# Start-up of the hybrid layer reworked: the a_v and c_v projections share one GEMM, with a new weight layout, load and split order, and prefetch schedule

A Trainium2 kernel in Tile, reviewed for correctness before it was run.

## The reference

~~~python
import math
import jax
import jax.numpy as jnp
from jax import lax
import numpy as np
D_MODEL = 1024
BATCH = 1
SEQ = 256
DEPTH = 1
D_A = D_MODEL // 2
GMLP_GROUPS = 4
GMLP_CHUNK = 128
D_B = D_MODEL // 2
CONV_WIDTH = 31
HEAD_DIM = 64
N_HEADS = D_MODEL // 128
D_C = N_HEADS * HEAD_DIM
MOBA_BLOCK = 256
MOBA_TOPK = 3
Q_CHUNK = 128
N_BRANCH = 3
D_BRANCH = 512
W_IN_COLS = 3 * D_A + 3 * D_B + 4 * D_C + N_BRANCH * D_MODEL
ALPHA = (2 * DEPTH) ** 0.25
BETA = (8 * DEPTH) ** -0.25
LN_EPS = 1e-5
kernel_name = "hybrid_gmlp_conformer_moba_deepnorm"
def layer_norm(x, g, b):
    xf = x.astype(jnp.float32)
    mu = jnp.mean(xf, axis=-1, keepdims=True)
    var = jnp.mean(jnp.square(xf - mu), axis=-1, keepdims=True)
    y = (xf - mu) * lax.rsqrt(var + LN_EPS)
    return (y * g + b).astype(x.dtype)
def gmlp_spatial(v, sg_w, sg_b):
    B, S, _ = v.shape
    nc = S // GMLP_CHUNK
    cg = D_A // GMLP_GROUPS
    mask = jnp.tril(jnp.ones((GMLP_CHUNK, GMLP_CHUNK), dtype=bool))
    wm = jnp.where(mask[None], sg_w, jnp.zeros_like(sg_w))
    vc = v.reshape(B, nc, GMLP_CHUNK, GMLP_GROUPS, cg)
    z = jnp.einsum('gts,bnsgc->bntgc', wm, vc) + sg_b.T[None, None, :, :, None]
    return z.reshape(B, S, D_A)
def causal_depthwise_conv(x, w, b):
    C = x.shape[-1]
    y = lax.conv_general_dilated(
        x, w[:, None, :], window_strides=(1,), padding=[(CONV_WIDTH - 1, 0)],
        dimension_numbers=('NWC', 'WIO', 'NWC'), feature_group_count=C)
    return y + b
def moba_attention(q, k, v):
    B, S, H, Dh = q.shape
    nb = -(-S // MOBA_BLOCK)
    pad = nb * MOBA_BLOCK - S
    topk = min(MOBA_TOPK, nb)
    q = q.transpose(0, 2, 1, 3)
    k = jnp.pad(k.transpose(0, 2, 1, 3), ((0, 0), (0, 0), (0, pad), (0, 0)))
    v = jnp.pad(v.transpose(0, 2, 1, 3), ((0, 0), (0, 0), (0, pad), (0, 0)))
    kb = k.reshape(B, H, nb, MOBA_BLOCK, Dh)
    vb = v.reshape(B, H, nb, MOBA_BLOCK, Dh)
    kmean = jnp.mean(kb.astype(jnp.float32), axis=3)
    gate = jnp.einsum('bhsd,bhnd->bhsn', q.astype(jnp.float32), kmean)
    q_blk = jnp.arange(S) // MOBA_BLOCK
    past = jnp.arange(nb)[None, :] < q_blk[:, None]
    gate = jnp.where(past[None, None], gate, -jnp.inf)
    _, sel = lax.top_k(gate, topk)
    nq = S // Q_CHUNK
    q_c = q.reshape(B, H, nq, Q_CHUNK, Dh).transpose(2, 0, 1, 3, 4)
    sel_c = sel.reshape(B, H, nq, Q_CHUNK, topk).transpose(2, 0, 1, 3, 4)
    slopes = 2.0 ** (-(jnp.arange(1, H + 1, dtype=jnp.float32) * 8.0 / H))
    scale = Dh ** -0.5
    bi = jnp.arange(B)[:, None, None, None]
    hi = jnp.arange(H)[None, :, None, None]
    kpos = jnp.arange(MOBA_BLOCK)
    def one_chunk(args):
        qc, selc, c = args
        t = c * Q_CHUNK + jnp.arange(Q_CHUNK)
        blk = (c * Q_CHUNK) // MOBA_BLOCK
        kg = kb[bi, hi, selc]
        vg = vb[bi, hi, selc]
        lp = jnp.einsum('bhqd,bhqnkd->bhqnk', qc, kg).astype(jnp.float32) * scale
        spos = selc[..., None] * MOBA_BLOCK + kpos
        dist_p = (t[None, None, :, None, None] - spos).astype(jnp.float32)
        lp = lp - slopes[None, :, None, None, None] * dist_p
        valid = (jnp.arange(topk) < blk)[None, None, None, :, None]
        lp = jnp.where(valid, lp, -jnp.inf).reshape(B, H, Q_CHUNK, topk * MOBA_BLOCK)
        ko = lax.dynamic_index_in_dim(kb, blk, axis=2, keepdims=False)
        vo = lax.dynamic_index_in_dim(vb, blk, axis=2, keepdims=False)
        lo = jnp.einsum('bhqd,bhkd->bhqk', qc, ko).astype(jnp.float32) * scale
        dist_o = t[:, None] - (blk * MOBA_BLOCK + kpos)[None, :]
        lo = jnp.where(dist_o[None, None] >= 0,
                       lo - slopes[None, :, None, None] * dist_o.astype(jnp.float32)[None, None],
                       -jnp.inf)
        p = jax.nn.softmax(jnp.concatenate([lp, lo], axis=-1), axis=-1).astype(vb.dtype)
        out = jnp.einsum('bhqn,bhqnd->bhqd', p[..., :topk * MOBA_BLOCK],
                         vg.reshape(B, H, Q_CHUNK, topk * MOBA_BLOCK, Dh))
        out = out + jnp.einsum('bhqk,bhkd->bhqd', p[..., topk * MOBA_BLOCK:], vo)
        return out
    out = lax.map(one_chunk, (q_c, sel_c, jnp.arange(nq)))
    return out.transpose(1, 0, 3, 2, 4).reshape(B, S, H * Dh)
def hybrid_layer(x, w_in, sg_w, sg_b, v_ln_g, v_ln_b, conv_w, conv_b, cv_ln_g, cv_ln_b,
                 w_branch, w_out, ln_g, ln_b):
    B, S, D = x.shape
    h = x @ w_in
    cuts = np.cumsum([D_A, D_A, D_A, D_B, D_B, D_B, D_C, D_C, D_C, D_C])
    (a_u, a_v, a_g, b_val, b_glu, b_g, c_q, c_k, c_v, c_g, merge) = jnp.split(h, cuts, axis=-1)
    y_a = a_u * gmlp_spatial(layer_norm(a_v, v_ln_g, v_ln_b), sg_w, sg_b)
    y_a = y_a * jax.nn.silu(a_g)
    glu = b_val * jax.nn.sigmoid(b_glu)
    cv = jax.nn.silu(layer_norm(causal_depthwise_conv(glu, conv_w, conv_b), cv_ln_g, cv_ln_b))
    y_b = cv * jax.nn.silu(b_g)
    att = moba_attention(c_q.reshape(B, S, N_HEADS, HEAD_DIM),
                         c_k.reshape(B, S, N_HEADS, HEAD_DIM),
                         c_v.reshape(B, S, N_HEADS, HEAD_DIM))
    y_c = att * jax.nn.silu(c_g)
    ys = jnp.stack([y_a, y_b, y_c], axis=2)
    branch = jnp.einsum('bsnc,ncd->bsnd', ys, w_branch)
    gates = jax.nn.sigmoid(merge.reshape(B, S, N_BRANCH, D))
    mixed = jnp.sum(gates * branch, axis=2)
    out = mixed @ w_out
    return layer_norm(ALPHA * x + out, ln_g, ln_b)
def setup_inputs(seed: int = 0) -> dict:
    key = jax.random.key(seed)
    ks = jax.random.split(key, 16)
    f32 = jnp.float32
    cg_t = GMLP_CHUNK
    return {
        "x": jax.random.normal(ks[0], (BATCH, SEQ, D_MODEL), f32),
        "w_in": jax.random.normal(ks[1], (DEPTH, D_MODEL, W_IN_COLS), f32) * D_MODEL ** -0.5,
        "sg_w": jax.random.normal(ks[2], (DEPTH, GMLP_GROUPS, cg_t, cg_t), f32) * cg_t ** -0.5,
        "sg_b": 1.0 + 0.01 * jax.random.normal(ks[3], (DEPTH, GMLP_GROUPS, cg_t), f32),
        "v_ln_g": 1.0 + 0.02 * jax.random.normal(ks[4], (DEPTH, D_A), f32),
        "v_ln_b": 0.02 * jax.random.normal(ks[5], (DEPTH, D_A), f32),
        "conv_w": jax.random.normal(ks[6], (DEPTH, CONV_WIDTH, D_B), f32) * CONV_WIDTH ** -0.5,
        "conv_b": 0.02 * jax.random.normal(ks[7], (DEPTH, D_B), f32),
        "cv_ln_g": 1.0 + 0.02 * jax.random.normal(ks[8], (DEPTH, D_B), f32),
        "cv_ln_b": 0.02 * jax.random.normal(ks[9], (DEPTH, D_B), f32),
        "w_branch": jax.random.normal(ks[10], (DEPTH, N_BRANCH, D_BRANCH, D_MODEL), f32) * (D_BRANCH ** -0.5) * BETA,
        "w_out": jax.random.normal(ks[11], (DEPTH, D_MODEL, D_MODEL), f32) * (D_MODEL ** -0.5) * BETA,
        "ln_g": 1.0 + 0.02 * jax.random.normal(ks[12], (DEPTH, D_MODEL), f32),
        "ln_b": 0.02 * jax.random.normal(ks[13], (DEPTH, D_MODEL), f32),
    }
def reference(x, w_in, sg_w, sg_b, v_ln_g, v_ln_b, conv_w, conv_b, cv_ln_g, cv_ln_b,
              w_branch, w_out, ln_g, ln_b):
    for l in range(DEPTH):
        x = hybrid_layer(x, w_in[l], sg_w[l], sg_b[l], v_ln_g[l], v_ln_b[l], conv_w[l], conv_b[l],
                         cv_ln_g[l], cv_ln_b[l], w_branch[l], w_out[l], ln_g[l], ln_b[l])
    return x
_first_inputs = setup_inputs
def setup_inputs(seed=0):
    import zlib
    import numpy as np
    out = dict(_first_inputs(seed))
    spreads = {}
    factors = {'sg_b': 8.0,
     'v_ln_g': 8.0,
     'v_ln_b': 8.0,
     'conv_b': 8.0,
     'cv_ln_g': 8.0,
     'cv_ln_b': 8.0,
     'ln_g': 2.886,
     'ln_b': 2.747}
    for name, (base, spread) in spreads.items():
        noise = np.random.default_rng([zlib.crc32(name.encode()), seed]).standard_normal(out[name].shape)
        drawn = base * np.exp(spread * noise) if base else spread * noise
        out[name] = jnp.asarray(drawn.astype(out[name].dtype))
    for name, factor in factors.items():
        out[name] = (out[name] * factor).astype(out[name].dtype)
    return out
_narrow_inputs = setup_inputs
def setup_inputs(seed=0):
    out = dict(_narrow_inputs(seed))
    wider = {'sg_b': 12.0,
     'v_ln_g': 9.47,
     'v_ln_b': 8.46,
     'cv_ln_g': 8.6,
     'cv_ln_b': 8.63,
     'ln_g': 3.24,
     'ln_b': 3.25}
    for name, times in wider.items():
        mean = out[name].mean()
        out[name] = (mean + times * (out[name] - mean)).astype(out[name].dtype)
    return out
_drawn_inputs = setup_inputs
def setup_inputs(seed=0):
    import zlib
    import numpy as np
    out = dict(_drawn_inputs(seed))
    spreads = {}
    factors = {}
    for name, (base, spread) in spreads.items():
        noise = np.random.default_rng([zlib.crc32(name.encode()), seed]).standard_normal(out[name].shape)
        drawn = base * np.exp(spread * noise) if base else spread * noise
        out[name] = jnp.asarray(drawn.astype(out[name].dtype))
    for name, factor in factors.items():
        out[name] = (out[name] * factor).astype(out[name].dtype)
    return out
~~~

## The kernel before

This version passed the check below.

~~~python
from contextlib import ExitStack
import concourse.bass as bass
import concourse.tile as tile
from concourse import mybir
from concourse.masks import make_identity
from concourse._compat import with_exitstack
F32 = mybir.dt.float32
F32R = mybir.dt.float32r
BF16 = mybir.dt.bfloat16
AF = mybir.ActivationFunctionType
ALU = mybir.AluOpType
AX = mybir.AxisListType
P = 128
S = 256
D = 1024
KD = D // P
DA = 512
G = 4
H = 8
HD = 64
TAPS = 31
NCH = 4
EPS = 1e-5
ALPHA = 2.0 ** 0.25
BIG = 3.0e38
DIST = 384
WARM = 14
STORES = ((0, 448), (448, 800), (800, 1024))
CONV = 3
SPLITS = {2: 4, 3: 4, 4: 2, 38: 2, 39: 2, 40: 4, 41: 4}
A_U, A_V, A_G, B_VAL, B_GLU, B_G, C_Q, C_K, C_V, C_G, MERGE = [DA * i for i in range(11)]
PLAN = [
    ("tok", "a_v", A_V), ("ch", "c_q", C_Q), ("ch", "c_k", C_K), ("ch", "b_glu", B_GLU),
    ("ch", "b_val", B_VAL), ("tok", "c_v", C_V), ("tok", "a_u", A_U), ("tok", "a_g", A_G),
    ("ch", "c_g", C_G), ("ch", "b_g", B_G),
    ("tok", "m0a", MERGE), ("tok", "m0b", MERGE + 512), ("br", "br0", 0),
    ("tok", "m2a", MERGE + 2 * D), ("tok", "m2b", MERGE + 2 * D + 512), ("br", "br2", 2),
    ("tok", "m1a", MERGE + D), ("tok", "m1b", MERGE + D + 512), ("br", "br1", 1),
    ("out", "out", 0), ("out", "out", 512),
]
NW = 2 * len(PLAN)
def lay_out_weights(np, w_in, w_branch, w_out):
    parts = []
    for kind, _, c in PLAN:
        for half in range(2):
            if kind == "tok":
                a = w_in[512 * half:512 * (half + 1), c:c + 512].reshape(4, P, 1, 512)
            elif kind == "ch":
                a = w_in[:, c + 256 * half:c + 256 * (half + 1)].reshape(8, P, 2, P)
            elif kind == "br":
                a = w_branch[c][:, 512 * half:512 * (half + 1)].reshape(4, P, 1, 512)
            else:
                a = w_out[512 * half:512 * (half + 1), c:c + 512].reshape(4, P, 1, 512)
            parts.append(a.transpose(1, 2, 0, 3).reshape(P, 2048))
    return np.stack(parts)
@with_exitstack
def hybrid_kernel(ctx: ExitStack, tc: tile.TileContext, xt, x, wts, sgw, chan, rows, out):
    nc = tc.nc
    const = ctx.enter_context(tc.tile_pool(name="const", bufs=1))
    wp = ctx.enter_context(tc.tile_pool(name="wp", bufs=4))
    big = ctx.enter_context(tc.tile_pool(name="big", bufs=17))
    work = ctx.enter_context(tc.tile_pool(name="work", bufs=2))
    mm_ps = ctx.enter_context(tc.tile_pool(name="mm_ps", bufs=4, space=bass.MemoryType.PSUM))
    aux_ps = ctx.enter_context(tc.tile_pool(name="aux_ps", bufs=4, space=bass.MemoryType.PSUM))
    def one(shape, name, dt=F32):
        return const.tile(shape, dt, name=name)
    def four(shape, name, dt=F32):
        return big.tile([P, *shape], dt, name=name, tag="four")
    def steps(n, pieces):
        return [slice(n // pieces * i, n // pieces * (i + 1)) for i in range(pieces)]
    def split(hi, lo, src):
        nc.scalar.copy(hi, src)
        nc.vector.tensor_tensor(lo, src, hi.bitcast(F32), op=ALU.subtract)
    def mm3(o, s, m, start, stop):
        nc.tensor.matmul(o, s[0], m[0], start=start, stop=False)
        nc.tensor.matmul(o, s[0], m[1], start=False, stop=False)
        nc.tensor.matmul(o, s[1], m[0], start=False, stop=stop)
    xh = [four([4, S], f"xh{n}", F32R) for n in range(2)]
    xl = [four([4, S], f"xl{n}", F32R) for n in range(2)]
    raws, his, los = {}, {}, {}
    def load(i, pieces=1):
        raws[i] = wp.tile([P, 2048], F32, name="raw", bufs=5)
        for w in steps(2048, pieces):
            nc.sync.dma_start(raws[i][:, w], wts[i][:, w])
    def split_w(i, pieces=1):
        his[i] = wp.tile([P, 2048], F32R, name="hi")
        los[i] = wp.tile([P, 2048], F32R, name="lo")
        for w in steps(2048, pieces):
            split(his[i][:, w], los[i][:, w], raws[i][:, w])
    idle = one([P, S], "idle", BF16)
    nc.vector.memset(idle, 0.0)
    spare = aux_ps.tile([P, 512], F32, name="aux")
    for _ in range(WARM):
        nc.tensor.matmul(spare[:, 0:S], idle[:, 0:P], idle, start=True, stop=True)
    xr = [four([4, S], f"xr{n}") for n in range(2)]
    for i in range(2):
        raws[i] = wp.tile([P, 2048], F32, name="raw", bufs=5)
        his[i] = wp.tile([P, 2048], F32R, name="hi")
        los[i] = wp.tile([P, 2048], F32R, name="lo")
    for k in range(KD):
        q, kk = divmod(k, 4)
        nc.sync.dma_start(xr[q][:, kk], xt[:, k])
        for n in steps(512, 2 if k == 0 else 1):
            w = slice(512 * kk + n.start, 512 * kk + n.stop)
            nc.sync.dma_start(raws[q][:, w], wts[q][:, w])
    load(2, 2)
    for k in range(KD):
        q, kk = divmod(k, 4)
        with tc.manual_schedule(engines={mybir.EngineType.Activation, mybir.EngineType.DVE}):
            split(xh[q][:, kk], xl[q][:, kk], xr[q][:, kk])
            for n in steps(512, 2 if k == 0 else 1):
                w = slice(512 * kk + n.start, 512 * kk + n.stop)
                split(his[q][:, w], los[q][:, w], raws[q][:, w])
    load(3, 2)
    ident = one([P, P], "ident")
    make_identity(nc, ident)
    ch = one([P, NCH, TAPS + 4], "ch")
    sg_raw = one([P, G, P], "sg_raw")
    vec = four([2, DA], "vec")
    vg, vb = vec[:, 0], vec[:, 1]
    nhalf = one([P, 2], "nhalf")
    nc.gpsimd.memset(nhalf, -0.5)
    ones = one([P, P], "ones")
    nc.gpsimd.memset(ones, 1.0 / DA)
    dist = one([P, DIST], "dist")
    nc.gpsimd.iota(dist[:, 0:P], pattern=[[-1, P]], base=0, channel_multiplier=1,
                   allow_small_or_imprecise_dtypes=True)
    nc.gpsimd.iota(dist[:, P:], pattern=[[-1, S]], base=P, channel_multiplier=1,
                   allow_small_or_imprecise_dtypes=True)
    nc.gpsimd.affine_select(out=dist[:, 0:P], in_=dist[:, 0:P], compare_op=ALU.is_ge, fill=BIG,
                            base=0, pattern=[[-1, P]], channel_multiplier=1)
    nc.gpsimd.affine_select(out=dist[:, P:], in_=dist[:, P:], compare_op=ALU.is_ge, fill=BIG,
                            base=P, pattern=[[-1, S]], channel_multiplier=1)
    glu = one([P, NCH, TAPS - 1 + S], "glu")
    nc.gpsimd.memset(glu[:, :, 0:TAPS - 1], 0.0)
    def load_vec():
        nc.sync.dma_start(vec.rearrange("p a d -> p (a d)"), rows[0:1024].partition_broadcast(P))
    def more_loads():
        nc.sync.dma_start(ch, chan)
        nc.sync.dma_start(sg_raw, sgw)
        nc.gpsimd.affine_select(out=sg_raw, in_=sg_raw, compare_op=ALU.is_ge, fill=0.0, base=0,
                                pattern=[[0, G], [1, P]], channel_multiplier=-1)
    def rstd_of(var, name):
        n = var.shape[1]
        ve = work.tile([P, n], F32, name=name + "e")
        nc.vector.tensor_scalar(ve, var, EPS, None, op0=ALU.add)
        r = work.tile([P, n], F32, name=name)
        nc.gpsimd.tensor_tensor(r, ve, nhalf[:, 0:n], op=ALU.pow)
        return r
    def layer_norm_rows(dst, src, mean, rstd, g, b):
        nc.vector.scalar_tensor_tensor(dst, src, mean, g, op0=ALU.subtract, op1=ALU.mult)
        nc.vector.scalar_tensor_tensor(dst, dst, rstd, b, op0=ALU.mult, op1=ALU.add)
    def gemm_tok(i, cons, mid):
        pts = [mm_ps.tile([P, 512], F32, name="mm") for _ in range(2)]
        for k in range(KD):
            q, kk = divmod(k, 4)
            for n in steps(512, 2 if (i, k) == (0, 0) else 1):
                cols = slice(512 * kk + n.start, 512 * kk + n.stop)
                w = (his[i + q][:, cols], los[i + q][:, cols])
                for t in range(2):
                    mm3(pts[t][:, n], tuple(z[q][:, kk, P * t:P * (t + 1)] for z in (xh, xl)), w,
                        k == 0 and n.start == 0, k == KD - 1)
            if k == 3:
                mid()
        for t in range(2):
            cons(t, pts[t])
    def gemm_ch(i):
        pt = mm_ps.tile([P, 2, S], F32, name="mm")
        for c in range(2):
            for k in range(KD):
                cols = slice(P * (KD * c + k), P * (KD * c + k + 1))
                mm3(pt[:, c], (his[i][:, cols], los[i][:, cols]),
                    (xh[k // 4][:, k % 4], xl[k // 4][:, k % 4]), k == 0, k == KD - 1)
        return pt
    vn = four([2, DA], "vn")
    ya = four([2, DA], "ya")
    def use_a_v(t, pt):
        st = work.tile([P, 6], F32, name="st")
        nc.vector.bn_stats(st, pt)
        mv = work.tile([P, 2], F32, name="mv")
        nc.vector.bn_aggr(mv, st)
        r = rstd_of(mv[:, 1:2], "vr")
        layer_norm_rows(vn[:, t], pt, mv[:, 0:1], r, vg, vb)
    def spatial(t):
        pz = aux_ps.tile([P, G, P], F32, name="aux")
        for g in range(G):
            nc.tensor.matmul(pz[:, g], sg_raw[:, g], vn[:, t, P * g:P * (g + 1)], start=True, stop=True)
        nc.vector.tensor_tensor(ya[:, t].rearrange("p (g c) -> p g c", g=G), pz,
                                ch[:, :, TAPS + 3, None].to_broadcast([P, G, P]), op=ALU.add)
    sig = four([NCH, S], "sig")
    cv = four([NCH, S], "cv")
    def use_b_glu(h):
        def cons(pt):
            nc.scalar.activation(sig[:, 2 * h:2 * h + 2], pt, AF.Sigmoid)
        return cons
    def use_b_val(h):
        def cons(pt):
            nc.vector.tensor_tensor(glu[:, 2 * h:2 * h + 2, TAPS - 1:], pt, sig[:, 2 * h:2 * h + 2],
                                    op=ALU.mult)
        return cons
    def conv(j):
        for c in range(NCH):
            src = glu[:, c, j:j + S]
            w = ch[:, c, j:j + 1]
            if j == 0:
                nc.vector.tensor_scalar(cv[:, c], src, w, ch[:, c, TAPS:TAPS + 1], op0=ALU.mult,
                                        op1=ALU.add)
            else:
                nc.vector.scalar_tensor_tensor(cv[:, c], src, w, cv[:, c], op0=ALU.mult, op1=ALU.add)
    taps = iter(range(TAPS))
    def convs(n):
        for _, j in zip(range(n), taps):
            conv(j)
    yh, yl = {}, {}
    gate_b, gate_c = four([NCH, S], "gate_b"), four([NCH, S], "gate_c")
    def new_y(n):
        yh[n], yl[n] = four([NCH, S], f"yh{n}", F32R), four([NCH, S], f"yl{n}", F32R)
    def over_channels(src, name):
        a = work.tile([P, 2, S], F32, name=name + "a", bufs=1)
        nc.gpsimd.tensor_tensor(a, src[:, 0:2], src[:, 2:4], op=ALU.add)
        b = work.tile([P, S], F32, name=name + "b", bufs=1)
        nc.gpsimd.tensor_tensor(b, a[:, 0], a[:, 1], op=ALU.add)
        return b
    sums = {}
    def conv_mean():
        convs(TAPS)
        sums[0] = over_channels(cv, "cs")
    def conv_centre():
        pm = aux_ps.tile([P, 512], F32, name="aux")
        nc.tensor.matmul(pm[:, 0:S], ones, sums[0], start=True, stop=True)
        nc.vector.tensor_tensor(cv, cv, pm[:, None, 0:S].to_broadcast([P, NCH, S]), op=ALU.subtract)
        sq = four([NCH, S], "sq")
        nc.scalar.activation(sq, cv, AF.Square)
        sums[1] = over_channels(sq, "cs")
    def conv_var():
        pv = aux_ps.tile([P, 512], F32, name="aux")
        for t in range(2):
            nc.tensor.matmul(pv[:, 2 * t:2 * t + 2], sums[1][:, P * t:P * (t + 1)], ones[:, 0:2],
                             start=True, stop=True)
        sums[2] = rstd_of(pv[:, 0:4:2], "br")
    def conv_scale():
        pr = aux_ps.tile([P, 512], F32, name="aux")
        for t in range(2):
            nc.tensor.transpose(pr[:, P * t:P * (t + 1)], sums[2][:, t:t + 1].to_broadcast([P, P]),
                                ident)
        nc.vector.tensor_tensor(cv, cv, pr[:, None, 0:S].to_broadcast([P, NCH, S]), op=ALU.mult)
    def conv_gate():
        for c in range(NCH):
            nc.scalar.activation(cv[:, c], cv[:, c], AF.Silu, bias=ch[:, c, TAPS + 2:TAPS + 3],
                                 scale=ch[:, c, TAPS + 1:TAPS + 2])
        y = four([NCH, S], "y1")
        nc.vector.tensor_tensor(y, cv, gate_b, op=ALU.mult)
        new_y(1)
        split(yh[1], yl[1], y)
    qs, kd, kl = ([four([NCH, S], f"{n}{r}", F32R) for r in range(2)] for n in ("qs", "kd", "kl"))
    own = (slice(0, HD), slice(HD, P))
    for r in range(2):
        nc.gpsimd.memset(kl[r][own[1 - r]].bitcast(F32), 0.0)
    v = four([2, DA], "v")
    def use_q(h):
        def cons(pt):
            c = slice(2 * h, 2 * h + 2)
            for r in range(2):
                d, e = own[r], own[1 - r]
                nc.scalar.mul(qs[r][d, c], pt[d], HD ** -0.5)
                nc.vector.scalar_tensor_tensor(qs[r][e, c], pt[d], HD ** -0.5,
                                               qs[r][d, c].bitcast(F32), op0=ALU.mult,
                                               op1=ALU.subtract)
        return cons
    def use_k(h):
        def cons(pt):
            c = slice(2 * h, 2 * h + 2)
            for r in range(2):
                d, e = own[r], own[1 - r]
                split(kd[r][d, c], kl[r][d, c], pt[d])
                nc.scalar.copy(kd[r][e, c], pt[d])
        return cons
    def use_v(t, pt):
        nc.scalar.copy(v[:, t], pt)
    lg = [four([2, DIST], f"lg{j}") for j in range(H // 2)]
    nmax, tot, inv = (one([P, 2, H], n) for n in ("nmax", "tot", "inv"))
    parts = (slice(0, P), slice(P, DIST))
    def scores(j):
        pq = [aux_ps.tile([P, 512], F32, name="aux") for _ in range(2)]
        for r in range(2):
            for t in range(2):
                keys, ts = slice(0, P * (t + 1)), slice(P * t, P * (t + 1))
                nc.tensor.matmul(pq[r][:, parts[t]], qs[r][:, j, ts], kd[r][:, j, keys], start=True,
                                 stop=False)
                nc.tensor.matmul(pq[r][:, parts[t]], qs[r][:, j, ts], kl[r][:, j, keys], start=False,
                                 stop=True)
        for r in range(2):
            nc.vector.scalar_tensor_tensor(lg[j][:, r], dist, -(2.0 ** -(2 * j + r + 1.0)),
                                           pq[r][:, 0:DIST], op0=ALU.mult, op1=ALU.add)
    def softmax(j):
        hs = slice(2 * j, 2 * j + 2)
        for t in range(2):
            nc.vector.tensor_reduce(nmax[:, t, hs], lg[j][:, :, parts[t]], axis=AX.X, op=ALU.max,
                                    negate=True)
        for r in range(2):
            h = 2 * j + r
            for t in range(2):
                e = lg[j][:, r, parts[t]]
                nc.scalar.activation(e, e, AF.Exp, bias=nmax[:, t, h:h + 1],
                                     accum_out=tot[:, t, h:h + 1])
        nc.vector.reciprocal(inv[:, :, hs], tot[:, :, hs])
        for r in range(2):
            for t in range(2):
                e = lg[j][:, r, parts[t]]
                nc.scalar.mul(e, e, inv[:, t, 2 * j + r:2 * j + r + 1])
    att, turned = {}, {}
    def turn(j):
        for r in range(2):
            pt = aux_ps.tile([P, 512], F32, name="aux")
            for b in range(3):
                nc.tensor.transpose(pt[:, P * b:P * (b + 1)], lg[j][:, r, P * b:P * (b + 1)], ident)
            turned[r] = work.tile([P, DIST], F32, name="turned")
            nc.scalar.copy(turned[r], pt[:, 0:DIST])
    def values(j):
        if j % 2 == 0:
            att[j // 2] = aux_ps.tile([P, 2, S], F32, name="aux")
        for b, (keys, q) in enumerate(((0, slice(0, S)), (1, slice(P, S)))):
            for r in range(2):
                d = HD * (2 * j + r)
                w = turned[r][:, 0:S] if b == 0 else turned[r][:, S:]
                nc.tensor.matmul(att[j // 2][HD * r:HD * (r + 1), j % 2, q], v[:, keys, d:d + HD], w,
                                 start=b == 0, stop=b == 1)
        if j % 2 == 1:
            h = j // 2
            if h == 0:
                new_y(2)
            c = slice(2 * h, 2 * h + 2)
            y = work.tile([P, 2, S], F32, name="y")
            nc.vector.tensor_tensor(y, gate_c[:, c], att[h], op=ALU.mult)
            split(yh[2][:, c], yl[2][:, c], y)
    def use_a_u(t, pt):
        nc.vector.tensor_tensor(ya[:, t], ya[:, t], pt, op=ALU.mult)
    def use_a_g(t, pt):
        gate = work.tile([P, DA], F32, name="ga")
        nc.scalar.activation(gate, pt, AF.Silu)
        nc.vector.tensor_tensor(ya[:, t], ya[:, t], gate, op=ALU.mult)
    def turn_split(dst, t, src):
        pt = aux_ps.tile([P, NCH, P], F32, name="aux")
        for c in range(NCH):
            nc.tensor.transpose(pt[:, c], src[:, P * c:P * (c + 1)], ident)
        split(*(z[:, :, P * t:P * (t + 1)] for z in dst), pt)
    def turn_a(t):
        if t == 0:
            new_y(0)
        turn_split((yh[0], yl[0]), t, ya[:, t])
    def use_gate(gate):
        def for_half(h):
            return lambda pt: nc.scalar.activation(gate[:, 2 * h:2 * h + 2], pt, AF.Silu)
        return for_half
    gates, mixed, mth, mtl, xres, res = {}, {}, {}, {}, {}, {}
    def use_merge(n):
        def cons(t, pt):
            if t == 0:
                gates[n] = four([2, 512], "gate")
            nc.scalar.activation(gates[n][:, t], pt, AF.Sigmoid)
        return cons
    def branch(i, n):
        first, last = n == 0, n == 1
        for t in range(2):
            for half in range(2):
                pt = mm_ps.tile([P, 512], F32, name="mm")
                for c in range(NCH):
                    a = tuple(z[n][:, c, P * t:P * (t + 1)] for z in (yh, yl))
                    cols = slice(512 * c, 512 * (c + 1))
                    mm3(pt, a, (his[i + half][:, cols], los[i + half][:, cols]), c == 0, c == NCH - 1)
                if first and half == 0:
                    mixed[t] = four([D], f"mixed{t}")
                m, g = mixed[t][:, 512 * half:512 * (half + 1)], gates[half][:, t]
                if first:
                    nc.vector.tensor_tensor(m, g, pt, op=ALU.mult)
                else:
                    nc.vector.tensor_tensor(g, g, pt, op=ALU.mult)
                    nc.vector.tensor_tensor(m, m, g, op=ALU.add)
                if last and (t, half) != (0, 0):
                    turn_mixed(*((0, 0) if t == 0 else (half, 1 - half)))
    def turn_mixed(t, half):
        if t == 0:
            mth[half], mtl[half] = (four([NCH, S], f"mt{w}{half}", F32R) for w in "hl")
        turn_split((mth[half], mtl[half]), t, mixed[t][:, 512 * half:512 * (half + 1)])
    fin = one([P, 2, 4, 6], "fin")
    fvec = {}
    def late_loads():
        for t in range(2):
            xres[t] = four([D], f"xres{t}")
            nc.sync.dma_start(xres[t], x[P * t:P * (t + 1)])
        for n in range(2):
            fvec[n] = four([D], f"fvec{n}")
            r0 = 1024 + D * n
            nc.sync.dma_start(fvec[n], rows[r0:r0 + D].partition_broadcast(P))
    def out_part(i, t, c0, cols, n):
        pt = mm_ps.tile([P, 512], F32, name="mm")
        for k in range(KD):
            q, kk = divmod(k, 4)
            w0 = 512 * kk + c0 % 512
            w = (his[i + q][:, w0:w0 + cols], los[i + q][:, w0:w0 + cols])
            mm3(pt[:, 0:cols], tuple(z[q][:, kk, P * t:P * (t + 1)] for z in (mth, mtl)), w, k == 0,
                k == KD - 1)
        if c0 == 0:
            res[t] = four([D], f"res{t}")
        r = res[t][:, c0:c0 + cols]
        nc.vector.scalar_tensor_tensor(r, xres[t][:, c0:c0 + cols], ALPHA, pt[:, 0:cols],
                                       op0=ALU.mult, op1=ALU.add)
        nc.vector.bn_stats(fin[:, t, n], r)
    def finish(t, n):
        r = res[t]
        mv = work.tile([P, 2], F32, name="mv")
        nc.vector.bn_aggr(mv, fin[:, t, 0:n].rearrange("p a b -> p (a b)"))
        mean, rs = mv[:, 0:1], rstd_of(mv[:, 1:2], "vr")
        g, b = fvec[0], fvec[1]
        nc.vector.scalar_tensor_tensor(r, r, mean, g, op0=ALU.subtract, op1=ALU.mult)
        for n, (c0, c1) in enumerate(STORES):
            c = slice(c0, c1)
            nc.vector.scalar_tensor_tensor(r[:, c], r[:, c], rs, b[:, c], op0=ALU.mult, op1=ALU.add)
            (nc.scalar if n == 1 else nc.sync).dma_start(out[P * t:P * (t + 1), c], r[:, c])
    def output(i):
        out_part(i, 0, 0, 512, 0)
        turn_mixed(1, 1)
        out_part(i + 2, 0, 512, 512, 1)
        finish(0, 2)
        out_part(i, 1, 0, 512, 0)
        out_part(i + 2, 1, 512, 256, 1)
        out_part(i + 2, 1, 768, 256, 2)
        finish(1, 3)
    def at(f, *args):
        return lambda: f(*args)
    AFTER = {
        "a_v": ([load_vec], []), "c_q": ([more_loads], []),
        "b_glu": ([], [at(scores, 0), at(scores, 1), at(softmax, 0), at(softmax, 1)]),
        "b_val": ([at(scores, 2), at(scores, 3), at(softmax, 2), at(softmax, 3)], []),
        "c_v": ([at(spatial, 0)], [at(spatial, 1)]),
        "c_g": ([at(turn, 0)], [at(turn_a, 0), at(values, 0), at(turn, 1)]),
        "b_g": ([at(turn_a, 1), at(values, 1), at(turn, 2)], [at(values, 2), at(turn, 3)]),
        "m0a": ([at(values, 3)], []),
        "m2a": ([conv_mean], []), "m2b": ([conv_centre], [conv_var]),
        "br2": ([], [conv_scale, conv_gate]),
        "m1b": ([], [late_loads]),
    }
    USE = {"a_v": use_a_v, "b_glu": use_b_glu, "b_val": use_b_val, "c_q": use_q, "c_k": use_k,
           "c_v": use_v, "a_u": use_a_u, "a_g": use_a_g, "c_g": use_gate(gate_c),
           "b_g": use_gate(gate_b)}
    def prefetch(i):
        if 3 < i + 3 < NW:
            load(i + 3)
        if i + 2 < NW:
            split_w(i + 2, SPLITS.get(i + 2, 1))
    for b, (kind, name, c) in enumerate(PLAN):
        i = 2 * b
        def after(half):
            for f in AFTER.get(name, ((), ()))[half]:
                f()
            if b >= 5:
                convs(CONV)
        if kind == "ch":
            for h in range(2):
                prefetch(i + h)
                USE[name](h)(gemm_ch(i + h))
                after(h)
        else:
            prefetch(i)
            prefetch(i + 1)
            if kind == "tok":
                gemm_tok(i, USE[name] if name in USE else use_merge("ab".index(name[2])), at(after, 0))
            elif kind == "br":
                branch(i, c)
            elif c:
                output(i - 2)
            after(1)
def kernel(**inputs):
    import numpy as _np
    import concourse.bacc as _bacc
    import concourse.tile as _tile
    from concourse import mybir as _mybir
    from concourse.bass_utils import run_bass_kernel_spmd as _run
    a = {k: _np.asarray(v) for k, v in inputs.items()}
    x = a["x"].reshape(S, D)
    chan = _np.concatenate([a["conv_w"][0], a["conv_b"], a["cv_ln_g"], a["cv_ln_b"],
                            a["sg_b"].reshape(1, DA)], axis=0)
    arrays = {
        "xt": x.T.reshape(KD, P, S).transpose(1, 0, 2),
        "x": x,
        "wts": lay_out_weights(_np, a["w_in"][0], a["w_branch"][0], a["w_out"][0]),
        "sgw": a["sg_w"][0].transpose(2, 0, 1),
        "chan": chan.reshape(TAPS + 4, NCH, P).transpose(2, 1, 0),
        "rows": _np.concatenate([a["v_ln_g"][0], a["v_ln_b"][0], a["ln_g"][0], a["ln_b"][0]]),
    }
    arrays = {f"in_{k}_dram": _np.ascontiguousarray(v) for k, v in arrays.items()}
    nc = _bacc.Bacc("TRN2", target_bir_lowering=False, num_devices=1)
    args = [nc.dram_tensor(k, v.shape, _mybir.dt.from_np(v.dtype), kind="ExternalInput").ap()
            for k, v in arrays.items()]
    out = nc.dram_tensor("out_0_dram", (S, D), F32, kind="ExternalOutput").ap()
    with _tile.TileContext(nc, schedule_with_timeline_sim=True) as tc:
        hybrid_kernel(tc, *args, out)
    r = _run(nc, [arrays], core_ids=[0])
    return r.results[0]["out_0_dram"].reshape(1, S, D)
~~~

## The change

The start of the kernel is bound by the arrival of x and the first weights, so each arriving k-slice should feed more matmul work. The a_v and c_v projections are merged into one GEMM over 1024 columns. Its weights are packed as four tiles of two k-slices each, and it accumulates into four PSUM banks at once. x now arrives in three DMAs, the warm-up is longer, the prefetch chain starts at weight tile 4, and the spatial gating and the convolution taps move to match the new order.

~~~diff
--- before.py
+++ after.py
@@ -23,16 +23,16 @@
 EPS = 1e-5
 ALPHA = 2.0 ** 0.25
 BIG = 3.0e38
 DIST = 384
-WARM = 14
+WARM = 18
 STORES = ((0, 448), (448, 800), (800, 1024))
 CONV = 3
-SPLITS = {2: 4, 3: 4, 4: 2, 38: 2, 39: 2, 40: 4, 41: 4}
+SPLITS = {4: 4, 5: 2, 38: 2, 39: 2, 40: 4, 41: 4}
 A_U, A_V, A_G, B_VAL, B_GLU, B_G, C_Q, C_K, C_V, C_G, MERGE = [DA * i for i in range(11)]
 PLAN = [
-    ("tok", "a_v", A_V), ("ch", "c_q", C_Q), ("ch", "c_k", C_K), ("ch", "b_glu", B_GLU),
-    ("ch", "b_val", B_VAL), ("tok", "c_v", C_V), ("tok", "a_u", A_U), ("tok", "a_g", A_G),
+    ("two", "a_v", (A_V, C_V)), ("two", "c_v", None), ("ch", "c_q", C_Q), ("ch", "c_k", C_K),
+    ("ch", "b_glu", B_GLU), ("ch", "b_val", B_VAL), ("tok", "a_u", A_U), ("tok", "a_g", A_G),
     ("ch", "c_g", C_G), ("ch", "b_g", B_G),
     ("tok", "m0a", MERGE), ("tok", "m0b", MERGE + 512), ("br", "br0", 0),
     ("tok", "m2a", MERGE + 2 * D), ("tok", "m2b", MERGE + 2 * D + 512), ("br", "br2", 2),
     ("tok", "m1a", MERGE + D), ("tok", "m1b", MERGE + D + 512), ("br", "br1", 1),
@@ -41,8 +41,13 @@
 NW = 2 * len(PLAN)
 def lay_out_weights(np, w_in, w_branch, w_out):
     parts = []
     for kind, _, c in PLAN:
+        if kind == "two":
+            if c is not None:
+                a = np.concatenate([w_in[:, n:n + 512] for n in c], axis=1).reshape(4, 2, P, D)
+                parts += list(a.transpose(0, 2, 1, 3).reshape(4, P, 2048))
+            continue
         for half in range(2):
             if kind == "tok":
                 a = w_in[512 * half:512 * (half + 1), c:c + 512].reshape(4, P, 1, 512)
             elif kind == "ch":
@@ -92,27 +97,29 @@
     spare = aux_ps.tile([P, 512], F32, name="aux")
     for _ in range(WARM):
         nc.tensor.matmul(spare[:, 0:S], idle[:, 0:P], idle, start=True, stop=True)
     xr = [four([4, S], f"xr{n}") for n in range(2)]
-    for i in range(2):
+    for i in range(4):
         raws[i] = wp.tile([P, 2048], F32, name="raw", bufs=5)
         his[i] = wp.tile([P, 2048], F32R, name="hi")
         los[i] = wp.tile([P, 2048], F32R, name="lo")
+    X_LOADS = {0: slice(0, 1), 1: slice(1, 4), 4: slice(4, 8)}
     for k in range(KD):
-        q, kk = divmod(k, 4)
-        nc.sync.dma_start(xr[q][:, kk], xt[:, k])
-        for n in steps(512, 2 if k == 0 else 1):
-            w = slice(512 * kk + n.start, 512 * kk + n.stop)
+        q, kk = divmod(k, 2)
+        if k in X_LOADS:
+            c = X_LOADS[k]
+            nc.sync.dma_start(xr[k // 4][:, c.start % 4:(c.stop - 1) % 4 + 1], xt[:, c])
+        for n in steps(D, 2 if k == 0 else 1):
+            w = slice(D * kk + n.start, D * kk + n.stop)
             nc.sync.dma_start(raws[q][:, w], wts[q][:, w])
-    load(2, 2)
     for k in range(KD):
-        q, kk = divmod(k, 4)
+        q, kk = divmod(k, 2)
         with tc.manual_schedule(engines={mybir.EngineType.Activation, mybir.EngineType.DVE}):
-            split(xh[q][:, kk], xl[q][:, kk], xr[q][:, kk])
-            for n in steps(512, 2 if k == 0 else 1):
-                w = slice(512 * kk + n.start, 512 * kk + n.stop)
+            split(xh[k // 4][:, k % 4], xl[k // 4][:, k % 4], xr[k // 4][:, k % 4])
+            for n in steps(D, 2):
+                w = slice(D * kk + n.start, D * kk + n.stop)
                 split(his[q][:, w], los[q][:, w], raws[q][:, w])
-    load(3, 2)
+    load(4, 2)
     ident = one([P, P], "ident")
     make_identity(nc, ident)
     ch = one([P, NCH, TAPS + 4], "ch")
     sg_raw = one([P, G, P], "sg_raw")
@@ -153,18 +160,32 @@
     def gemm_tok(i, cons, mid):
         pts = [mm_ps.tile([P, 512], F32, name="mm") for _ in range(2)]
         for k in range(KD):
             q, kk = divmod(k, 4)
-            for n in steps(512, 2 if (i, k) == (0, 0) else 1):
-                cols = slice(512 * kk + n.start, 512 * kk + n.stop)
-                w = (his[i + q][:, cols], los[i + q][:, cols])
-                for t in range(2):
-                    mm3(pts[t][:, n], tuple(z[q][:, kk, P * t:P * (t + 1)] for z in (xh, xl)), w,
-                        k == 0 and n.start == 0, k == KD - 1)
+            cols = slice(512 * kk, 512 * (kk + 1))
+            w = (his[i + q][:, cols], los[i + q][:, cols])
+            for t in range(2):
+                mm3(pts[t], tuple(z[q][:, kk, P * t:P * (t + 1)] for z in (xh, xl)), w, k == 0,
+                    k == KD - 1)
             if k == 3:
                 mid()
         for t in range(2):
             cons(t, pts[t])
+    def gemm_two(cons, before):
+        pts = [[mm_ps.tile([P, 512], F32, name="mm") for _ in range(2)] for _ in range(2)]
+        for k in range(KD):
+            q, kk = divmod(k, 2)
+            if kk == 0:
+                before(q)
+            for n in range(2):
+                cols = slice(D * kk + 512 * n, D * kk + 512 * (n + 1))
+                w = (his[q][:, cols], los[q][:, cols])
+                for t in range(2):
+                    x = tuple(z[k // 4][:, k % 4, P * t:P * (t + 1)] for z in (xh, xl))
+                    mm3(pts[n][t], x, w, k == 0, k == KD - 1)
+        for n in range(2):
+            for t in range(2):
+                cons[n](t, pts[n][t])
     def gemm_ch(i):
         pt = mm_ps.tile([P, 2, S], F32, name="mm")
         for c in range(2):
             for k in range(KD):
@@ -428,12 +449,11 @@
         finish(1, 3)
     def at(f, *args):
         return lambda: f(*args)
     AFTER = {
-        "a_v": ([load_vec], []), "c_q": ([more_loads], []),
+        "c_q": ([more_loads], []), "c_k": ([at(spatial, 0)], [at(spatial, 1)]),
         "b_glu": ([], [at(scores, 0), at(scores, 1), at(softmax, 0), at(softmax, 1)]),
         "b_val": ([at(scores, 2), at(scores, 3), at(softmax, 2), at(softmax, 3)], []),
-        "c_v": ([at(spatial, 0)], [at(spatial, 1)]),
         "c_g": ([at(turn, 0)], [at(turn_a, 0), at(values, 0), at(turn, 1)]),
         "b_g": ([at(turn_a, 1), at(values, 1), at(turn, 2)], [at(values, 2), at(turn, 3)]),
         "m0a": ([at(values, 3)], []),
         "m2a": ([conv_mean], []), "m2b": ([conv_centre], [conv_var]),
@@ -443,20 +463,25 @@
     USE = {"a_v": use_a_v, "b_glu": use_b_glu, "b_val": use_b_val, "c_q": use_q, "c_k": use_k,
            "c_v": use_v, "a_u": use_a_u, "a_g": use_a_g, "c_g": use_gate(gate_c),
            "b_g": use_gate(gate_b)}
     def prefetch(i):
-        if 3 < i + 3 < NW:
+        if 4 < i + 3 < NW:
             load(i + 3)
-        if i + 2 < NW:
+        if 4 <= i + 2 < NW:
             split_w(i + 2, SPLITS.get(i + 2, 1))
     for b, (kind, name, c) in enumerate(PLAN):
         i = 2 * b
         def after(half):
             for f in AFTER.get(name, ((), ()))[half]:
                 f()
-            if b >= 5:
+            if b >= 6:
                 convs(CONV)
-        if kind == "ch":
+        if name == "a_v":
+            load_vec()
+            gemm_two((use_a_v, use_v), prefetch)
+        elif name == "c_v":
+            pass
+        elif kind == "ch":
             for h in range(2):
                 prefetch(i + h)
                 USE[name](h)(gemm_ch(i + h))
                 after(h)
~~~

## The check

The check is the build for the chip, then a run in the instruction-level simulator with its race detector on. The run must end, and the outputs must be finite and agree with the reference within bounds. The ways it can end:

A. it passes
B. a data race: two accesses to the same memory (SBUF, PSUM or DRAM) that nothing orders, a PSUM bank conflict among them
C. a semaphore race: a wait that different increments can meet, or an increment or clear that is not ordered with a wait and can change what the wait sees
D. deadlock or hang: instructions wait on each other for ever, whether the build finds the cycle, the simulator stops, or the run times out
E. NaN or inf turns up in an output or on the way
F. wrong values: finite, but they differ from the reference by more than the check allows
G. a read of memory that was never written or still holds another tile's data, or an access out of bounds
H. the build refuses the kernel: no space, an operand or instruction that the hardware rules do not allow, or a check of the builder such as low-precision accumulation
I. the chip stops the program with an error

## The review, before the run

**Weight layout.** `reshape(4, 2, P, D)` followed by `transpose(0, 2, 1, 3)` puts row 256q + 128kk + p at tile q, partition p, column `D * kk + col`. `gemm_two` reads `D * kk + 512 * n` with `q, kk = divmod(k, 2)`, so n=0 is a_v and n=1 is c_v. The "two" entries give 4 parts and the other 19 entries give 38. The total of 42 equals `NW`, so later indices keep their meaning.

**x loads.** The slices 0:1, 1:4 and 4:8 map to `xr[0][:, 0:1]`, `xr[0][:, 1:4]` and `xr[1][:, 0:4]`. All eight chunks are written before the splits read them.

**raw, hi and lo slots.**
- raw has 5 slots. Tiles 0..3 and `load(4, 2)` fill them, and first writes come in index order.
- In `gemm_two`, `before(q)` does nothing for q=0 and q=1. q=2 gives `load(5)` and `split_w(4)`; q=3 gives `load(6)` and `split_w(5)`.
- `load(5)` takes raw 0's slot, whose splits come earlier in the code.
- hi and lo have 4 slots, all taken by tiles 0..3. `his[4]` needs `his[0]` freed; its readers are k=0 and k=1, issued before `before(2)` at k=4. `his[5]` likewise follows k=2 and k=3.
- c_q starts at i=4 and calls `prefetch(4)`, which gives `load(7)` and `split_w(6)`. Skipping the c_v entry loses nothing, because prefetch 2 and 3 already ran.

**PSUM.** `gemm_two` holds four `mm` tiles of one bank each, exactly `bufs=4`. With four aux banks that makes eight. The Trainium skill's PSUM page says a starting matmul clears the written bits of its whole bank. Each accumulation group here owns its bank and starts only at k=0, so no group clears another. The old half-bank start rule in `gemm_tok` is no longer needed, since no bank is split there now. The next `gemm_ch` waits for whichever of the four banks `use_a_v` or `use_v` frees first; the first consumer, `use_a_v(0)`, needs only vec and earlier work.

**The "four" tag, 17 slots: the place that deserves the least trust.** v and ya now come alive before attention scores. Live counts in code order:
- After the splits, xr0 and xr1 are free and xh/xl hold 4. The kl memsets make 6, vec 7 and vn 8. vec is freed by `use_a_v(1)`, then v makes 8 again.
- c_q adds qs0 and qs1: 10. c_k adds kd0 and kd1: 12. `spatial(0)` adds ya: 13. `spatial(1)` frees vn: 12.
- b_glu adds sig: 13. `scores(0)` and `scores(1)` add two lg tiles: 15.
- b_val half 0 adds lg2 and lg3: 17. sig is still live here, because `use_b_val(1)` reads it.

The peak is exactly 17, against 16 before. cv is not yet written, because conv now begins at `b >= 6`. After `scores(3)` the six q/k tiles are freed, leaving 11. From a_u onward the live set matches the old one. Every wait is therefore on an earlier reader, and no slot cycle forms.

**Order of uses.** `more_loads` runs in c_q half 0, and `spatial` runs in c_k, so sg_raw and ch are written before they are read. glu is complete after `use_b_val(1)` at b=5, and the first conv is at b=6. A conv at b=5 would have read channels 2 and 3 of glu unwritten, and the raised bound avoids that. Taps issued are 24 through b_g, 6 in m0a and 1 in m0b, making 31 before `conv_mean`.

**Races.** No manual semaphores were added. `manual_schedule` covers only splits whose slots are all free at first write. All new buffer reuse goes through pool tiles with tracked readers.

**Names and shapes.** The `x` in `gemm_two` is local, so `late_loads` still sees the DRAM argument. Moving operands are 512 columns, the TensorE limit and already used before. The SBUF footprint is unchanged, since no buffer count or tile size grew.

**Numerics.** a_v and c_v keep the same three-product split and k order, so values should match the passing version.

Chances: A 92%, B 1%, C 1%, D 3%, E 0.5%, F 1%, G 0.5%, H 0.5%, I 0.5%.

Forecast: A.

## The result

The version passed the check. It also gave the right result on a Trainium2 chip.

## An earlier try

An earlier version of this change read memory that it had not written, or went out of bounds:

~~~text
RuntimeError: Attempt to read data for sbuf tensor vec_206 (id: 29) accessed memory that's uninitialized
~~~

From that version to this one:

~~~diff
--- before.py
+++ after.py
@@ -476,8 +476,8 @@
             if b >= 6:
                 convs(CONV)
         if name == "a_v":
+            load_vec()
             gemm_two((use_a_v, use_v), prefetch)
-            load_vec()
         elif name == "c_v":
             pass
         elif kind == "ch":
~~~

## Why

The version passed, and one earlier try shows one slip that breaks it.

**vec.** `layer_norm_rows` reads `vg` and `vb`, which are views of `vec`. `use_a_v` calls it from inside `gemm_two`, in the loop that runs `cons[n](t, pts[n][t])`. The old kernel wrote `vec` through the hook `"a_v": ([load_vec], [])`, which `gemm_tok` ran at `k == 3`, ahead of its consumers. The new table has no such hook, so the write now depends on `load_vec()` standing on the line before `gemm_two((use_a_v, use_v), prefetch)`.

In the earlier try the two lines were the other way round. Dependencies follow code order, so the later DMA could not supply the earlier reads, and the run stopped on `sbuf tensor vec_206`, which was "uninitialized". Moving that one call is the whole difference between the two versions, so this cause is settled.

**PSUM in the merged GEMM.** `pts` holds four `mm` tiles of one bank each, against `bufs=4`. Each group starts only at `k == 0` and owns its bank. The Trainium skill's page on PSUM says that a starting matmul clears the written bits of the whole bank in the quadrants it writes. Two groups sharing a bank could therefore have lost a partial sum.

A fifth open bank would find no free slot. Its first matmul would come before the consumers in code order, waiting for a bank that those later consumers free, so the schedule would have to move the other groups' later matmuls ahead of it or end in a deadlock over slots (not run).

**Weights.** `reshape(4, 2, P, D)` and `D * kk + 512 * n` agree: two k-slices per tile, with a_v in the first 512 columns and c_v in the next. The layout emits 4 + 19 × 2 = 42 tiles, so the later indices stand. `split_w(4)` runs in `before(2)`, after the matmuls of k=0 and k=1 that read `his[0]`. `split_w(5)` runs in `before(3)`, after those of k=2 and k=3 that read `his[1]`.

**glu and the taps.** `b_val` moved from plan index 4 to 5, and the bound moved with it to `if b >= 6:`. With the old bound, `conv` after the first half of `b_val` would read channels 2 and 3 of `glu`, where only the leading 30 columns had been set (not run). Four entries from `a_u` to `b_g` give 24 taps, `m0a` gives 6 and `m0b` the last one, so all 31 are issued before `conv_mean`.

**The "four" tag.** When `lg[2]` is first written, the live tiles are 4 for x, 6 for q and k, `v`, `ya`, `sig`, and three `lg` tiles: 16 of 17. `lg[3]` is first written after all the matmuls of `scores(3)`, which are the last readers of `qs`, `kd` and `kl`. Even if none of those has been released yet, the count is 17. No first write therefore waits for a reader that comes later in the code.

The evidence does not settle how many slots were in use at once, or how large the error was within the bounds. It also does not show whether the new start is faster.

## On a chip

This version also gave the right result on a Trainium2 chip, as the result above states. Two engines meeting in one PSUM bank and quadrant, which the skill's PSUM page says raises an error on the chip and can spoil data, is among the races that the check already looks for; the chip result does not say how many runs it covers.

## The review in hindsight

The forecast was right. What supported it was tracing moved writes against their first readers and reused slots against their last ones: the `his[4]` and `his[5]` timing, the four `mm` banks, and the `b >= 6` bound for `glu`.

One closing step is missing. The review says that the first consumer "needs only vec and earlier work", and its "Order of uses" paragraph covers `sg_raw`, `ch` and `glu`. Its slot count lists vec before vn, but it never quotes the `load_vec()` line that puts the write of `vec` first. The earlier try failed at exactly that place. The diff showed the need for the check, since the hook `"a_v": ([load_vec], [])` is deleted and `gemm_two` calls its consumers itself.

The slot count is also slightly too strict. "The peak is exactly 17" counts `qs`, `kd` and `kl` as held while `lg[3]` is written. Their last readers are the matmuls of `scores(3)`, which come before that write in code order. The largest set that must be held at a first write is 16, so the place said to deserve least trust had one slot to spare.

## What to carry to other kernels

When a load that ran from a hook in the middle of a loop is moved, find the first reader of its buffer in code order and confirm that the new call stands before it, including readers called from inside a helper. The run with `load_vec()` one line too late failed on an uninitialised read. When operations are merged so that more accumulations are open at once, count the banks against the pool and give each group that starts on its own its own bank, or its own quadrants of a bank, since a starting matmul clears the written bits of the whole bank in its quadrants.
